# A change to a kernel

A Trainium2 kernel in Tile. Each change is traced through the code before it is run; then its result is given, and at the end why.

## The inputs

From the reference program:

~~~python
D_MODEL = 1024
BATCH = 1
SEQ = 2048
DEPTH = 1
DEC_BATCH = 1
DEC_SEQ = 32
PAST_LEN = 1024
CHUNK = 64
BAND_CHUNKS = 8
WINDOW_A = BAND_CHUNKS * CHUNK
H_A = 8
HD_A = 64
MAX_REL = 128
H_B = 4
DK_B = 64
DV_B = 128
GK_RANK = 16
GK_NORM = 16.0
GLA_BLOCK = 16
D_FF = 2816
CONV_W = 3
EPS = 1e-6
NEG_INF = -1e30
W_A = H_A * HD_A
W_BK = H_B * DK_B
W_BV = H_B * DV_B
IN_SIZES = (W_A, W_A, W_A, W_BK, W_BK, W_BV, W_BV, GK_RANK, D_MODEL, D_MODEL)
D_IN = 3 * W_A + 2 * W_BK + 2 * W_BV + GK_RANK + 2 * D_MODEL
kernel_name = 'hybrid_chunkband_gla_convffn_step'
_drawn_inputs = setup_inputs
def setup_inputs(seed: int = 0) -> dict:
    key = jax.random.key(seed)
    ks = jax.random.split(key, 26)
    kv_rows = min(WINDOW_A, PAST_LEN)
    def nrm(k, shape, scale):
        return jax.random.normal(k, shape, jnp.float32) * scale
    return {
        'x_prompt': nrm(ks[0], (BATCH, SEQ, D_MODEL), 1.0),
        'x_sample': nrm(ks[1], (DEC_BATCH, DEC_SEQ, D_MODEL), 1.0),
        'cache_k_a': nrm(ks[2], (DEPTH, DEC_BATCH, kv_rows, H_A, HD_A), 1.0),
        'cache_v_a': nrm(ks[3], (DEPTH, DEC_BATCH, kv_rows, H_A, HD_A), 1.0),
        'state_gla': nrm(ks[4], (DEPTH, DEC_BATCH, H_B, DK_B, DV_B), 1.0),
        'state_conv': nrm(ks[5], (DEPTH, DEC_BATCH, CONV_W - 1, 2 * D_FF), 1.0),
        'c_prompt': nrm(ks[6], (BATCH, D_MODEL), 1.0),
        'c_sample': nrm(ks[7], (DEC_BATCH, D_MODEL), 1.0),
        'w_ada': nrm(ks[8], (DEPTH, D_MODEL, 6 * D_MODEL), 0.5 * D_MODEL ** -0.5),
        'b_ada': nrm(ks[9], (DEPTH, 6 * D_MODEL), 0.01),
        'g_pre_mix': 1.0 + nrm(ks[10], (DEPTH, D_MODEL), 0.05),
        'g_post_mix': 1.0 + nrm(ks[11], (DEPTH, D_MODEL), 0.05),
        'g_pre_ffn': 1.0 + nrm(ks[12], (DEPTH, D_MODEL), 0.05),
        'g_post_ffn': 1.0 + nrm(ks[13], (DEPTH, D_MODEL), 0.05),
        'w_in': nrm(ks[14], (DEPTH, D_MODEL, D_IN), D_MODEL ** -0.5),
        'w_gk2': nrm(ks[15], (DEPTH, GK_RANK, W_BK), GK_RANK ** -0.5),
        'b_gk': nrm(ks[16], (DEPTH, W_BK), 0.1),
        'rel_bias': nrm(ks[17], (DEPTH, H_A, 2 * MAX_REL + 1), 0.5),
        'g_gla': 1.0 + nrm(ks[18], (DEPTH, DV_B), 0.05),
        'w_br_a': nrm(ks[19], (DEPTH, W_A, D_MODEL), W_A ** -0.5),
        'w_br_b': nrm(ks[20], (DEPTH, W_BV, D_MODEL), W_BV ** -0.5),
        'w_out': nrm(ks[21], (DEPTH, D_MODEL, D_MODEL), D_MODEL ** -0.5),
        'w_up': nrm(ks[22], (DEPTH, D_MODEL, 2 * D_FF), D_MODEL ** -0.5),
        'w_dw': nrm(ks[23], (DEPTH, CONV_W, 2 * D_FF), CONV_W ** -0.5),
        'b_dw': nrm(ks[24], (DEPTH, 2 * D_FF), 0.01),
        'w_down': nrm(ks[25], (DEPTH, D_FF, D_MODEL), D_FF ** -0.5),
    }
def setup_inputs(seed=0):
    import zlib
    import numpy as np
    out = dict(_drawn_inputs(seed))
    spreads = {}
    factors = {'g_post_mix': 4.072, 'g_post_ffn': 3.934, 'rel_bias': 3.326, 'g_gla': 3.955, 'b_dw': 8.0}
    for name, (base, spread) in spreads.items():
        noise = np.random.default_rng([zlib.crc32(name.encode()), seed]).standard_normal(out[name].shape)
        drawn = base * np.exp(spread * noise) if base else spread * noise
        out[name] = __import__('jax').numpy.asarray(drawn.astype(out[name].dtype))
    for name, factor in factors.items():
        out[name] = (out[name] * factor).astype(out[name].dtype)
    return out
~~~

## The kernel

This version passes the check below. Parts that the changes do not touch are left out, as marked.

~~~python
from contextlib import ExitStack
import numpy as np
import concourse.bass as bass
import concourse.tile as tile
from concourse import mybir
from concourse.masks import make_identity
from concourse._compat import with_exitstack
F32 = mybir.dt.float32
F32R = mybir.dt.float32r
U8 = mybir.dt.uint8
AF = mybir.ActivationFunctionType
OP = mybir.AluOpType
AX = mybir.AxisListType
PSUM = bass.MemoryType.PSUM
DRAM = bass.MemoryType.DRAM
D = 1024
KD = 8
TP, TS = 2048, 32
T = TP + TS
NT = 17
HA, HD = 8, 64
FF = 2816
MF = 22
EPS = 1e-6
NEG = -1e30
NCOL = 1552
NB = 416
ND = 260
WIN = 5136
def rows_of(t):
    return 128 if t < 16 else TS
def dap(ap, offset, dims):
    return bass.AP(tensor=ap.tensor, offset=ap.offset + offset, ap=dims)
def f32(ap):
    return ap.bitcast(F32)
def parts(c0, n):
    out = []
    if c0 < TP:
        out.append((0, min(n, TP - c0), 0))
    if c0 + n > TP:
        out.append((max(0, TP - c0), n, 1))
    return out
@with_exitstack
def encoder_step(ctx: ExitStack, tc: tile.TileContext, I, O):
    nc = tc.nc
    def pool(st, name, bufs=1, **kw):
        return st.enter_context(tc.tile_pool(name=name, bufs=bufs, reuse_waits="tile", **kw))
    def split(hi, lo, src, keep=False):
        i = nc.scalar.activation(hi, src, AF.Copy)
        if keep:
            tc.keep_in_program_order(i)
        nc.vector.tensor_sub(lo, src, f32(hi))
    def mm3(out, terms, first=True, last=True):
        n = len(terms)
        for i, (ah, al, bh, bl) in enumerate(terms):
            nc.tensor.matmul(out, ah, bh, start=first and i == 0, stop=False)
            nc.tensor.matmul(out, ah, bl, start=False, stop=False)
            nc.tensor.matmul(out, al, bh, start=False, stop=last and i == n - 1)
    ctx.enter_context(tc.manual_schedule(engines={mybir.EngineType.PE}))
    consts = pool(ctx, "consts")
    dram = ctx.enter_context(tc.tile_pool(name="dram", bufs=1, space=DRAM))
    ident = consts.tile([128, 128], F32, name="ident")
    make_identity(nc, ident)
    eps = consts.tile([128, 1], F32, name="eps")
    nc.vector.memset(eps, EPS)
    onef = consts.tile([128, 128], F32, name="onef")
    nc.vector.memset(onef, 1.0)
    ones = consts.tile([128, 128], F32R, name="ones")
    nc.vector.tensor_copy(ones, onef)
    mod = consts.tile([128, 6, KD, 2], F32, name="mod")
    bada = consts.tile([128, 6, KD], F32, name="bada")
    gch = consts.tile([128, 4, KD], F32, name="gch")
    sc = consts.tile([128, KD, 2], F32, name="sc")
    ct = consts.tile([128, KD, 2], F32, name="ct")
# ... lines 75 to 79 left out
    def ln_exp_table():
        tc.keep_in_program_order(nc.scalar.preload_act_table_set("natural_log_exp_and_others"))
    qs = dram.tile([HA, 128, T], F32, name="qs")
    ks = dram.tile([HA, 128, T], F32, name="ks")
    qbT = dram.tile([256, T], F32, name="qbT")
    kbT = dram.tile([256, T], F32, name="kbT")
    sgT = dram.tile([2048, T], F32, name="sgT")
    vn = dram.tile([T, NCOL], F32, name="vn")
    nbD = dram.tile([HA, 128, 256], F32, name="nbD")
    yaT = dram.tile([512, T], F32, name="yaT")
    ybT = dram.tile([512, T], F32, name="ybT")
    mbT = dram.tile([D, T], F32, name="mbT")
    x1T = dram.tile([D, T], F32, name="x1T")
    h2T = dram.tile([D, T], F32, name="h2T")
    def mod_finish(v, k0, n, src):
        ks_ = slice(k0, k0 + n)
        m = mod[:, v, ks_, :]
        nc.vector.tensor_add(m, src, bada[:, v, ks_].unsqueeze(2).to_broadcast([128, n, 2]))
        g = {1: 0, 2: 1, 4: 2, 5: 3}.get(v)
        if g is not None:
            gg = gch[:, g, ks_].unsqueeze(2).to_broadcast([128, n, 2])
            nc.vector.scalar_tensor_tensor(m, m, 1.0 if v in (1, 4) else 0.0, gg, op0=OP.add, op1=OP.mult)
    def rstd_bcast(pl, pps, tag, s, n, w, bufs=1):
        sh = pl.tile([128, w], F32R, name="sh", tag="sh")
        sl = pl.tile([128, w], F32R, name="sl", tag="sl")
        split(sh[:, :n], sl[:, :n], s)
        def finish():
            p = pps.tile([128, 512], F32, name="pst", tag=tag)
            nc.tensor.matmul(p[:, :n], ones, sh[:, :n], start=True, stop=False)
            nc.tensor.matmul(p[:, :n], ones, sl[:, :n], start=False, stop=True)
            r0 = pl.tile([128, w], F32, name="rst0", tag="sh")
            t = pl.tile([128, w], F32, name="rstt", tag="sl")
            r = pl.tile([128, w], F32, name="rstd", tag="rstd", bufs=bufs)
            nc.scalar.activation(r0[:, :n], p[:, :n], AF.Ln, bias=eps, scale=1.0 / D)
            nc.scalar.activation(r0[:, :n], r0[:, :n], AF.Exp, scale=-0.5)
            nc.vector.scalar_tensor_tensor(t[:, :n], p[:, :n], D * EPS, r0[:, :n], op0=OP.add, op1=OP.mult)
            nc.vector.scalar_tensor_tensor(t[:, :n], t[:, :n], -0.5 / D, r0[:, :n], op0=OP.mult, op1=OP.mult)
            nc.vector.scalar_tensor_tensor(r[:, :n], t[:, :n], 1.5, r0[:, :n], op0=OP.add, op1=OP.mult)
            return r[:, :n]
        return finish
    w_in = I["w_in"]
    TA = 4 * NB
    arena = pool(ctx, "arena")
    hA = [arena.tile([128, KD, TA], F32R, name=f"hA{x}") for x in range(2)]
    hB = []
    def h_at(x, k, c0, n):
        return hA[x][:, k, c0:c0 + n] if c0 < TA else hB[x][:, k, c0 - TA:c0 - TA + n]
# ... lines 127 to 129 left out
    def w_pieces(wp, c0, n, w, kp, wr=2):
        hi = wp.tile([128, KD, w], F32R, name="wh", tag="wh")
        lo = wp.tile([128, KD, w], F32R, name="wl", tag="wl")
        def piece(kk):
            raw = wp.tile([128, kp, w], F32, name="wr", tag="wr", bufs=wr)
            nc.sync.dma_start(raw[:, :, :n], dap(w_in, kk * 128 * WIN + c0, [[WIN, 128], [128 * WIN, kp], [1, n]]))
            nc.scalar.activation(hi[:, kk:kk + kp, :n], raw[:, :, :n], AF.Copy)
            nc.vector.tensor_sub(lo[:, kk:kk + kp, :n], raw[:, :, :n], f32(hi[:, kk:kk + kp, :n]))
        return (hi, lo), [lambda kk=kk: piece(kk) for kk in range(0, KD, kp)]
    def load_w(wp, c0, n, w, kp, wr=2):
        hl_, steps = w_pieces(wp, c0, n, w, kp, wr)
        for f in steps:
            f()
        return hl_
    def t_evac(stg, kind, c, b, p):
        cols = slice(NB * b, NB * b + NB)
        if kind in "qk":
            qh = stg.tile([128, NB], F32R, name="qh", tag="qh")
            ql = stg.tile([128, NB], F32R, name="ql", tag="ql")
# ... lines 149 to 158 left out
            if kind == "k" and a < NB * b + NB:
                kr = stg.tile([128, NB], F32, name="kr", tag="tx")
# ... lines 161 to 164 left out
        x = stg.tile([128, NB], F32, name="tx", tag="tx")
# ... lines 166 to 175 left out
    def t_terms(w, off, b, k):
        return (w[0][:, k, off:off + 128], w[1][:, k, off:off + 128], h_at(0, k, NB * b, NB), h_at(1, k, NB * b, NB))
    NH = 208
    late_w = {}
    with ExitStack() as st:
# ... lines 181 to 184 left out
        pp = pool(prep, "prep", side="right")
        ada_st = st.enter_context(ExitStack())
        pa = pool(ada_st, "ada")
        scp = pp.tile([128, KD, 32], F32, name="scp")
        nc.vector.memset(scp, 0.0)
        nc.vector.tensor_copy(scp[:, :, 0:2], sc)
        sel = pp.tile([128, 2], F32, name="sel")
# ... lines 192 to 194 left out
        XK = {}
        def prep_load(hb, q_=nc.sync):
            XK[hb] = []
            for k in range(0, KD, 4):
                x = pp.tile([128, 4, NH], F32, name="xk", tag="xk", bufs=5)
                q_.dma_start(x, dap(I["xT"], k * 128 * T + NH * hb, [[T, 128], [128 * T, 4], [1, NH]]))
                XK[hb].append(x)
        def prep_stats(hb, add):
            sq = pp.tile([128, 2, NH], F32, name="sq", tag="sq", bufs=2)
            for k in range(0, KD, 2):
                x = XK[hb][k // 4][:, k % 4:k % 4 + 2]
                if k == 0:
                    nc.scalar.activation(sq, x, AF.Square)
                    continue
                s2 = pp.tile([128, 2, NH], F32, name="sq2", tag="sq2")
                nc.scalar.activation(s2, x, AF.Square)
                add.tensor_add(sq, sq, s2)
            add.tensor_add(sq[:, 0], sq[:, 0], sq[:, 1])
            return lambda: rstd_bcast(pp, psx, "px", sq[:, 0], NH, NH, 2)
        def prep_apply(hb, r, ks_=range(KD)):
            for k in ks_:
                for a, e, s in parts(NH * hb, NH):
                    hi, lo = [h_at(x, k, NH * hb + a, e - a) for x in range(2)]
                    xs = XK[hb][k // 4][:, k % 4, a:e]
                    s1, s2 = mod[:, 1, k, s:s + 1], mod[:, 0, k, s:s + 1]
                    nc.vector.scalar_tensor_tensor(xs, xs, s1, r[:, a:e], op0=OP.mult, op1=OP.mult)
                    nc.scalar.activation(hi, xs, AF.Identity, bias=s2)
                    nc.vector.scalar_tensor_tensor(lo, xs, s2, f32(hi), op0=OP.add, op1=OP.subtract)
        PIECE = {}
        def ada_load(j, v):
            PIECE[j, v] = []
            for half in range(2):
                w = pa.tile([128, 4, 256], F32, name="wa", tag="wa", bufs=6)
                nc.sync.dma_start(w, dap(I["w_ada"], half * 512 * 6 * D + v * D + 256 * j,
                                         [[6 * D, 128], [128 * 6 * D, 4], [1, 256]]))
                PIECE[j, v].append(w)
        def ada(j, v):
            p = psx.tile([128, 512], F32, name="pm", tag="px")
            for k in range(KD):
                g = k % 4
                nc.tensor.matmul(p[32 * g:32 * g + 32, :256], scp[:, k, :], PIECE[j, v][k // 4][:, g],
                                 start=k < 4, stop=k >= 4)
            r = pp.tile([128, 256], F32, name="mr", tag="mr")
            nc.vector.tensor_copy(r, p[:, :256])
            def finish():
                for i in range(2):
                    nc.tensor.matmul(p[:, 256 + 2 * i:258 + 2 * i], r[:, 128 * i:128 * i + 128], sel,
                                     start=True, stop=True)
                mod_finish(v, 2 * j, 2, p[:, 256:260].rearrange("p (k s) -> p k s", s=2))
            return finish
# ... lines 245 to 250 left out
        w0, steps = zip(*[w_pieces(wp, c0, 256, 272, 2, 2) for _, c0 in first])
        def wave(b, ks_, ps, chunks=range(4)):
            for k in ks_:
                for i in chunks:
                    mm3(ps[i][:, :NB], [t_terms(w0[i // 2], 128 * (i % 2), b, k)], first=k == 0, last=k == KD - 1)
        def wave_tiles():
            return [psx.tile([128, 512], F32, name="px", tag="px") for _ in range(4)]
        def wave_evac(b, ps):
            for i in range(4):
                t_evac(stg, first[i // 2][0], i % 2, b, ps[i][:, :NB])
# ... lines 261 to 271 left out
        ps = wave_tiles()
        fins = {}
# ... lines 274 to 289 left out
        fins[2] = prep_stats(2, nc.gpsimd)
# ... lines 291 to 301 left out
        fins[3] = prep_stats(3, nc.gpsimd)
        wave(0, (2, ), ps)
        m1()
        m0 = ada(3, 1)
        prep_apply(0, r0, [4, 5])
        prep_apply(1, r1, [4, 5])
        wave(0, (3, ), ps)
        m0()
        m1 = ada(3, 0)
        r2 = fins.pop(2)()()
        wave(0, (4, ), ps)
        m1()
        prep_apply(0, r0, [6, 7])
        prep_apply(1, r1, [6, 7])
        prep_apply(2, r2)
        prep_load(5)
        wave(0, (5, ), ps)
        r3 = fins.pop(3)()()
        fins[4] = prep_stats(4, nc.gpsimd)
        prep_apply(3, r3)
        wave(0, (6, 7), ps)
        wave_evac(0, ps)
        ada_st.close()
        arena2 = pool(ar2, "arena2")
        hB.extend(arena2.tile([128, KD, NB], F32R, name=f"hB{x}") for x in range(2))
# ... lines 327 to 351 left out
        gg = wa.tile([128, 128], F32, name="gg")
        nc.sync.dma_start(gg, dap(I["g_gla"], 0, [[0, 128], [1, 128]]))
        def bias_tables():
            flip = wa.tile([128, 128], F32, name="flip")
# ... lines 356 to 358 left out
            cf = wa.tile([128, HA], F32, name="cf")
            nc.sync.dma_start(cf, dap(I["rel_rev"], 0, [[0, 128], [384, HA]]))
            for h in range(0, HA, 2):
                tr = wa.tile([128, 2, 256], F32, name="tr", tag="tr")
                nc.sync.dma_start(tr, dap(I["rel_rev"], h * 384, [[1, 128], [384, 2], [1, 256]]))
                yield
                p = psx.tile([128, 512], F32, name="pb", tag="px")
# ... lines 366 to 372 left out
        def mod_late(blk):
            acc = [wa.tile([128, 512], F32, name=f"acc{s}", tag=f"acc{s}") for s in range(2)]
            for k in range(KD):
                w = wa.tile([128, 512], F32, name="wa2", tag="wa2", bufs=2)
# ... lines 377 to 385 left out
            p = psx.tile([128, 512], F32, name="pw", tag="px")
# ... lines 387 to 391 left out
        def n_tile(c0, n, w, t):
            m = rows_of(t)
            p = psx.tile([128, 512], F32, name="pn", tag="px")
            mm3(p[:m, :n], [(h_at(0, k, 128 * t, m), h_at(1, k, 128 * t, m), w[0][:, k, :n], w[1][:, k, :n]) for k in range(KD)])
            x = stg.tile([128, 272], F32, name="nx", tag="nx")
# ... lines 397 to 410 left out
        def side():
            yield from bias_tables()
            for blk in range(4, 12):
                yield from mod_late(blk)
                yield
# ... lines 416 to 433 left out
    def dense(stg_, chunks, w, after):
        for x, (kind, c, c0) in enumerate(chunks):
            more = x + 1 < len(chunks)
            for i, b in enumerate(range(5) if more else (4, 0, 1, 2, 3)):
# ... lines 438 to 441 left out
                p = psm.tile([128, 512], F32, name="pm", tag="pm")
# ... lines 443 to 448 left out
    def pull(stream, n):
        for _ in range(n):
            next(stream, None)
    with ExitStack() as st:
# ... lines 453 to 458 left out
        cm = gp.tile([128, 640], F32R, name="cm")
        cmr = gp.tile([128, 640], F32, name="cmr", tag="E0")
        nc.sync.dma_start(cmr, I["cmat"])
        nc.vector.tensor_copy(cm, cmr)
        cmask = gp.tile([128, 128], U8, name="cmask")
        cmf = gp.tile([128, 128], F32, name="cmf", tag="qi0")
        nc.sync.dma_start(cmf, I["cmask"])
        nc.vector.tensor_copy(cmask, cmf)
        wgk = gp.tile([17, 256], F32, name="wgk")
        nc.sync.dma_start(wgk, I["wgk"])
        SBP, SBS = [], []
        for p in range(2):
            for x, sb in (("P", SBP), ("S", SBS)):
                s_ = gp.tile([128, 2, 128], F32, name=f"SB{x}{p}")
                nc.gpsimd.memset(s_, 0.0)
                sb.append(s_)
        qd = gp.tile([128, 2, 2, 256], F32, name="qbd")
        nc.vector.memset(qd, 0.0)
        at = gp.tile([128, 2, 2, 128], F32, name="att")
        nc.gpsimd.memset(at, 0.0)
        gl = gp.tile([17, 128], F32, name="glt")
        nc.vector.memset(gl, 1.0)
        def gla_chunk(c):
            SB = SBS if c == 16 else SBP
# ... lines 483 to 485 left out
            gk = gp.tile([128, 16], F32, name="gk", tag="gk", bufs=3)
            nc.sync.dma_start(gk[:n], vn[t0:t0 + n, 1536:1552])
            yield
            pz = pM.tile([128, 512], F32, name="pz", tag="pm")
# ... lines 490 to 492 left out
            vb = gp.tile([128, 512], F32, name="vb", tag="vb", bufs=2)
            nc.sync.dma_start(vb[:n], vn[t0:t0 + n, 512:1024])
            sg = gp.tile([128, 512], F32, name="sg", tag="sg", bufs=2)
            nc.sync.dma_start(sg[:n], vn[t0:t0 + n, 1024:1536])
            qk = gp.tile([128, 2, 2, 128], F32, name="qk", tag="qk", bufs=2)
            for x, src in enumerate((qbT, kbT)):
                nc.sync.dma_start(qk[:, x, :, :n], dap(src, t0, [[T, 128], [128 * T, 2], [1, n]]))
            pz = pM.tile([128, 512], F32, name="pz2", tag="pm")
            nc.tensor.matmul(pz[:n, :256], gl[:, :n], wgk, start=True, stop=True)
            z = pz[:n, :256]
            e1 = gp.tile([128, 256], F32, name="e1", tag="e1")
            u1 = gp.tile([128, 256], F32, name="u1", tag="u1")
# ... lines 505 to 511 left out
            ah = gp.tile([128, 256], F32R, name="ah", tag="ah")
            al = gp.tile([128, 256], F32R, name="al", tag="al")
            split(ah[:n], al[:n], u1[:n])
            yield
            EX, QI, KE, KD_ = [], [], [], []
            for p in range(2):
                E = gp.tile([128, 768], F32, name="E", tag=f"E{p}")
                sets = [(0, 256), (512, 640)] if sample else [(0, 320), (320, 640)]
                for a, e in sets:
                    ex = pE.tile([128, 512], F32, name="ex", tag="ex")
# ... lines 522 to 527 left out
                qi = gp.tile([128, 128], F32, name="qi", tag=f"qi{p}")
                ke = gp.tile([128, 128], F32, name="ke", tag=f"ke{p}")
                kd = gp.tile([128, 256], F32, name="kd", tag=f"kd{p}")
# ... lines 531 to 552 left out
            KN = []
            for p in range(2):
                kd = KD_[p]
                pa = pA.tile([128, 512], F32, name="pa", tag="pa")
# ... lines 557 to 569 left out
                pt = pM.tile([128, 512], F32, name="ptk", tag="pm")
                nc.tensor.transpose(pt[:n, 0:128], KE[p][:, :n], ident)
                kn = gp.tile([128, 128], F32, name="kn", tag=f"kn{p}")
# ... lines 573 to 575 left out
            po = pO.tile([128, 4, 128], F32, name="po", tag="po")
            for p in range(2):
                E = EX[p]
# ... lines 579 to 584 left out
                pu = pM.tile([128, 512], F32, name="pu", tag="pm")
# ... lines 586 to 595 left out
            ss = gp.tile([128, 12], F32, name="ss4", tag="ss4", bufs=2)
            y = gp.tile([128, 512], F32, name="y", tag="y")
# ... lines 598 to 608 left out
            pt = pM.tile([128, 4, 128], F32, name="pty", tag="pm")
            for h in range(4):
                nc.tensor.transpose(pt[:, h, :n], y[:n, 128 * h:128 * h + 128], ident[:n, :n])
            yt = gp.tile([128, 4, 128], F32, name="yt", tag="yt")
            nc.scalar.copy(yt[:, :, :n], pt[:, :, :n])
            nc.scalar.dma_start(dap(ybT, t0, [[T, 128], [128 * T, 4], [1, n]]), yt[:, :, :n])
        def state_io(SB, ext, store):
            for p in range(2):
                for j in range(2):
                    h = 2 * p + j
                    a, b = SB[p][64 * j:64 * j + 64, j, :], ext[64 * h:64 * h + 64, :]
                    if store:
                        nc.gpsimd.dma_start(b, a)
                    else:
                        nc.sync.dma_start(a, b)
# ... lines 624 to 626 left out
        def step(gen):
            if gen is not None:
                next(gen, None)
# ... lines 630 to 664 left out
    SEG = 348
    W = SEG + 2
    def area(a, at, k, n):
        return a[:, at:at + k * n].rearrange("p (k n) -> p k n", k=k)
    def gates_of(dp, b, m):
        sg = dp.tile([128, 2, ND], F32, name="sgd", tag="sgd", bufs=4)
        for x, (src, r0) in enumerate(((sgT, 128 * m), (mbT, 128 * m))):
            nc.sync.dma_start(sg[:, x], src[r0:r0 + 128, ND * b:ND * b + ND])
        return sg
    def block_loads(dp, b):
        hi = dp.tile([128, 4, ND], F32R, name="yh", tag="yh")
        lo = dp.tile([128, 4, ND], F32R, name="yl", tag="yl")
        raw = dp.tile([128, 4, ND], F32, name="yr", tag="yr")
        nc.sync.dma_start(raw, dap(yaT, ND * b, [[T, 128], [128 * T, 4], [1, ND]]))
        split(hi, lo, raw)
        return hi, lo, [gates_of(dp, b, m) for m in range(3)]
    with ExitStack() as st:
        stg = pool(st, "stgT", bufs=3)
# ... lines 683 to 688 left out
        KH, KL, V, NBT = {}, {}, {}, {}
        KB = 3
        S0_AT, S1_AT, L_AT, ST = 0.3, 0.45, 0.6, 1.0
        LATE = []
        def load_chunk(h, c):
            pair, j = divmod(h, 2)
            n = TS if c == 4 else 512
            if c == 4:
                kh = at_.tile([128, TS], F32R, name="kh4", tag="kh4")
                kl = at_.tile([128, TS], F32R, name="kl4", tag="kl4")
                vr = at_.tile([128, 1, 128], F32, name="vr4", tag="vr4")
            else:
                kh = at_.tile([128, 512], F32R, name="kh", tag="kh", bufs=KB)
                kl = at_.tile([128, 512], F32R, name="kl", tag="kl", bufs=KB)
                vr = at_.tile([128, 4, 128], F32, name="vr", tag="vr", bufs=KB)
            if c == 5:
                ck = at_.tile([128, 512], F32, name="ck", tag="P", bufs=4)
# ... lines 706 to 718 left out
            if c < 4:
                vs = at_.tile([128, 4, 2, 64], F32R, name="vs", tag="vs", bufs=KB)
                def values():
                    nc.scalar.activation(vs[:, :, 0, :], vr, AF.Copy)
                    nc.gpsimd.tensor_sub(vs[:, :, 1, :], vr, f32(vs[:, :, 0, :]))
                LATE.append(values)
            V[c] = (vr, vs)
        def load_bias(h):
            nb = at_.tile([128, 256], F32, name="nb", tag="nb", bufs=2)
            nc.sync.dma_start(nb, nbD[h])
            NBT[h] = nb
        def scores(h, i, q2, qc, keys, PN):
# ... lines 731 to 738 left out
            F = psF.tile([128, 512], F32, name="F", tag="F") if far else None
            N = PN[:, i % 2, :]
# ... lines 741 to 750 left out
            mx = at_.tile([128, 8], F32, name="mx", tag="mx", bufs=4)
            P = at_.tile([128, 640], F32, name="P", tag="P", bufs=4)
# ... lines 753 to 771 left out
        def unit(h, g):
# ... lines 773 to 776 left out
            q2 = at_.tile([128, 256], F32R, name="q2", tag="q2", bufs=3)
            if g == 8:
# ... lines 779 to 786 left out
                PN = psN.tile([128, 2, 256], F32, name="PN", tag="PN")
                P = scores(h, 16, q2, 0, keys, PN)
# ... lines 789 to 791 left out
            else:
# ... lines 793 to 799 left out
                PN = psN.tile([128, 2, 256], F32, name="PN", tag="PN")
# ... lines 801 to 817 left out
            py = psY.tile([128, 256], F32, name="py", tag="py")
            todo = []
            for x, (kt, use) in enumerate(steps):
                first, last = x == 0, x == len(steps) - 1
                pp_ = psP.tile([128, 2, 128], F32, name="pp", tag="pP")
                if g == 8:
                    kn = 128 if kt < 4 else TS
                    nc.tensor.transpose(pp_[:kn, 0, :TS], P[:TS, 128 * kt:128 * kt + kn], ident[:TS, :TS])
                    pt = at_.tile([128, 128], F32, name="pt", tag="pt", bufs=3)
                    nc.vector.tensor_copy(pt[:kn, :TS], pp_[:kn, 0, :TS])
                    todo.append([(py[0:64, :TS], vt[kt], pt[:kn, :TS], first, last)])
                else:
# ... lines 830 to 832 left out
                    if len(use) == 2:
                        pth = at_.tile([128, 2, 128], F32R, name="pth", tag="pth", bufs=3)
                        ptl = at_.tile([128, 2, 128], F32R, name="ptl", tag="ptl", bufs=3)
# ... lines 836 to 838 left out
                    else:
                        y = use[0]
                        pt = at_.tile([128, 128], F32, name="pt", tag="pt", bufs=3)
# ... lines 842 to 852 left out
            ya = at_.tile([64, 256], F32, name="ya", tag="ya", bufs=2)
# ... lines 854 to 856 left out
            else:
                yh = at_.tile([64, 256], F32, name="yh", tag="yh")
# ... lines 859 to 861 left out
        fA, fB = [[x.rearrange("p k t -> p (k t)") for x in h] for h in (hA, hB)]
        yb_ = [[area(a, c + 4 * NB * x, 4, NB) for x in range(2)]
               for a, c in [(fB[0], 0)] + [(fA[0], 8 * NB * b) for b in range(4)]]
        def k_tiles(*places):
            return [[a[:, c:c + D] for a, c in x] for x in zip(*places)]
        def both(a, c):
            return (a, c), (a, c + D)
        wa_ = k_tiles(*[both(fA[1], 2048 * k) for k in range(4)])
        wb_ = [[area(fB[1] if q == 0 else fA[1], 0 if q == 0 else 8192 + 2048 * (q - 1), 8, 256)[:, 4 * x:4 * x + 4]
                for x in range(2)] for q in range(3)]
        wb_.append([area(fA[1], 12288, 4, 256), area(fB[1], 2048, 4, 256)])
        wo_ = k_tiles(*[both(fA[0], 2048 * k) for k in range(4)], both(fA[1], 11200), both(fB[0], 0),
                      both(fB[1], 0), ((fA[0], 8192), (fB[0], 2048)))
        def load_half(w, src, k, half):
            cs = slice(512 * half, 512 * half + 512)
            raw = wt.tile([128, 512], F32, name="wr", tag="wr")
            nc.sync.dma_start(raw, src[128 * k:128 * k + 128, cs])
            split(w[0][k][:, cs], w[1][k][:, cs], raw)
        def load_wb(q):
            for k in (0, 2):
                raw = wt.tile([128, 2, 256], F32, name="wbr", tag="wr")
                nc.sync.dma_start(raw, dap(I["w_br_b"], k * 128 * D + 256 * q, [[D, 128], [128 * D, 2], [1, 256]]))
                split(wb_[q][0][:, k:k + 2], wb_[q][1][:, k:k + 2], raw)
        def raw_yb(b):
            out = []
            for k, tag in ((0, "wh"), (2, "wl")):
                raw = wt.tile([128, KD, 128], F32R, name="ybr", tag=tag)
                raw = f32(raw.rearrange("p a b -> p (a b)")[:, :2 * NB]).rearrange("p (k n) -> p k n", k=2)
                nc.sync.dma_start(raw, dap(ybT, k * 128 * T + NB * b, [[T, 128], [128 * T, 2], [1, NB]]))
                out.append(raw)
            return out
        def split_yb(b, raws):
            for k, raw in zip((0, 2), raws):
                split(yb_[b][0][:, k:k + 2], yb_[b][1][:, k:k + 2], raw)
        def ahead(i):
            if i == 1:
                yb0.append(raw_yb(0))
            elif i == 2:
                split_yb(0, yb0.pop())
            elif i == 3:
                load_wb(0)
        def branch_b():
            was = iter([(k, half) for half in range(2) for k in range(4)])
            for b in range(5):
                cols = slice(NB * b, NB * b + NB)
                for m in range(KD):
                    ms = slice(128 * m, 128 * m + 128)
                    if b == 0 and m in (0, 2, 4):
                        load_wb(m // 2 + 1)
                    if b < 4 and m == 2:
                        raws = raw_yb(b + 1)
                    if b < 4 and m == 4:
                        split_yb(b + 1, raws)
                    if (b, m) in ((1, 0), (1, 6), (2, 0), (2, 2), (2, 6), (3, 0), (3, 2), (3, 6)):
                        load_half(wa_, I["w_br_a"], *next(was))
                    tg = stg.tile([128, NB], F32, name="tg", tag="tx")
                    nc.sync.dma_start(tg, sgT[1024 + 128 * m:1024 + 128 * m + 128, cols])
                    p = psm.tile([128, 512], F32, name="pm", tag="pm")
                    wh, wl = [x[:, :, 128 * (m % 2):128 * (m % 2) + 128] for x in wb_[m // 2]]
                    for k in range(4):
                        mm3(p[:, :NB], [(wh[:, k], wl[:, k], yb_[b][0][:, k], yb_[b][1][:, k])],
                            first=k == 0, last=k == 3)
                        if k == 3:
                            nc.vector.scalar_tensor_tensor(tg, tg, 1.0, p[:, :NB], op0=OP.add, op1=OP.mult)
                            nc.sync.dma_start(mbT[ms, cols], tg)
                        yield
                        if b == 4 and k == 3:
                            load_half(wo_, I["w_out"], m // 2, m % 2)
        yb0 = []
        def fill():
            yield from dense(stg, [("g", i, 3088 + 128 * i) for i in range(16)], late_w.pop(1), ahead)
            yield from branch_b()
        filler = fill()
        units = [(h, g) for h in range(HA) for g in range(9)]
        left = 800 - 8
        us = [unit(*u) for u in units] + [None, None]
        def ustep(u):
            if u is not None:
                next(u)
        ustep(us[0])
# ... lines 942 to 969 left out
        mhl = pX.tile([128, 12 * W], F32R, name="mhl", tag="mhl")
        mh, ml = area(mhl, 0, KD, ND), area(mhl, KD * ND, KD, ND)
        fp0 = pool(ctx, "ff0", side="right")
        s1 = ctx.enter_context(ExitStack())
        dp = pool(s1, "dD1", side="right")
        loads = block_loads(dp, 0)
        pull(filler, 1 << 20)
# ... lines 977 to 980 left out
    s3 = ctx.enter_context(ExitStack())
    d3 = pool(s3, "dD3")
    ln_exp_table()
    def last_weights():
        for k in range(4, KD):
            for c in range(0, D, 256):
                raw = d3.tile([128, ND], F32, name="wq", tag="xD", bufs=3)
                nc.sync.dma_start(raw[:, :256], I["w_out"][128 * k:128 * k + 128, c:c + 256])
                split(wo_[0][k][:, c:c + 256], wo_[1][k][:, c:c + 256], raw[:, :256])
                yield
    def merge(b, loads, step, each=lambda: None):
        hi, lo, sgs = loads
        for m in range(KD):
            ms = slice(128 * m, 128 * m + 128)
            each()
            if m + 3 < KD:
                sgs.append(gates_of(dp, b, m + 3))
            sg = sgs[m]
            p = psX.tile([128, 512], F32, name="px", tag=f"x{m % 2}")
            mm3(p[:, :ND], [(wa_[0][k][:, ms], wa_[1][k][:, ms], hi[:, k], lo[:, k]) for k in range(4)])
            nc.vector.scalar_tensor_tensor(sg[:, 0], sg[:, 0], 1.0, p[:, :ND], op0=OP.add, op1=OP.mult)
            nc.gpsimd.tensor_add(sg[:, 0], sg[:, 0], sg[:, 1])
            nc.scalar.activation(mh[:, m], sg[:, 0], AF.Copy, scale=0.5)
            nc.vector.scalar_tensor_tensor(ml[:, m], sg[:, 0], 0.5, f32(mh[:, m]), op0=OP.mult, op1=OP.subtract)
            if m < KD - 2 and m % 2 == 0:
                step()
    def project(b, step):
        t0 = ND * b
        o = d3.tile([128, KD, ND], F32, name="oD", tag="oD", bufs=2)
        sa = d3.tile([128, ND], F32, name="sa", tag="sa")
        def mms(p, m, ks_):
            ms = slice(128 * m, 128 * m + 128)
            mm3(p[:, :ND], [(wo_[0][k][:, ms], wo_[1][k][:, ms], mh[:, k], ml[:, k]) for k in ks_],
                first=ks_[0] == 0, last=ks_[-1] == KD - 1)
        head = [psY.tile([128, 512], F32, name="po", tag="po") for _ in range(3)]
        for k in range(KD - 1):
            for m, p in enumerate(head):
                mms(p, m, [k])
        for m in range(KD):
# ... lines 1020 to 1022 left out
            else:
                p = psY.tile([128, 512], F32, name="po", tag="po")
# ... lines 1025 to 1028 left out
            else:
                sq = d3.tile([128, ND], F32, name="sqD", tag="sqD", bufs=2)
# ... lines 1031 to 1036 left out
    def norms(t0, o, fin):
        def load(m):
            xt = d3.tile([128, ND], F32, name="xD", tag="xD", bufs=3)
            nc.sync.dma_start(xt, I["xT"][128 * m:128 * m + 128, t0:t0 + ND])
            return xt
        xs = [load(m) for m in range(2)]
# ... lines 1043 to 1045 left out
        sa = d3.tile([128, ND], F32, name="sa2", tag="sa2")
        for m in range(KD):
# ... lines 1048 to 1055 left out
            else:
                sq = d3.tile([128, ND], F32, name="sqD", tag="sqD", bufs=2)
# ... lines 1058 to 1060 left out
            if m < KD - 1:
                yield
        fin = rstd_bcast(d3, psR, "pr", sa, ND, ND)
        yield
        yield
        r = fin()
        for m in range(KD):
            h2 = d3.tile([128, ND], F32, name="h2", tag="h2", bufs=2)
            for a, e, s in parts(t0, ND):
                nc.vector.scalar_tensor_tensor(h2[:, a:e], o[:, m, a:e], mod[:, 4, m, s:s + 1], r[:, a:e],
                                               op0=OP.mult, op1=OP.mult)
                nc.scalar.activation(h2[:, a:e], h2[:, a:e], AF.Identity, bias=mod[:, 3, m, s:s + 1])
            nc.sync.dma_start(h2T[128 * m:128 * m + 128, t0:t0 + ND], h2)
            if m % 2:
                yield
    NBLK = T // ND
    queue = []
    def step():
        while queue and next(queue[0], 1) == 1:
            queue.pop(0)
    rest = last_weights()
    def each():
        for _ in range(2):
            next(rest, None)
    for b in range(NBLK - 1):
        merge(b, loads, step, each)
        loads = block_loads(dp, b + 1)
        queue.append(project(b, step))
    merge(NBLK - 1, loads, step)
# ... lines 1090 to 1093 left out
    cw = fp0.tile([128, 44, 4], F32, name="cw")
    stT = fp0.tile([128, 44, 2], F32, name="stT")
    uc = fp0.tile([128, 44, 4], F32, name="uc")
# ... lines 1097 to 1099 left out
    WU = [[[area(fA[0], c + 1024 * (2 * x + y), KD, 128) for y in range(2)] for x in range(2)] for c in (9216, 4096)]
    WD = [[a[:, c + D * y:c + D * y + D] for y in range(2)]
          for a, c in ((fA[0], 0), (fA[0], 2048), (fA[1], 4 * KD * W))]
    ACT = [mhl[:, 2 * W * i:2 * W * i + 2 * W].rearrange("p (y w) -> p y w", y=2) for i in range(6)]
    def load_seg(i):
        t0, n = segs[i]
        last = t0 + n == T
        hi, lo = H2[i % 2]
        w = 2 + n + (2 if last else 0)
        def load(k):
            raw = fp0.tile([128, W], F32, name="h2r", tag="h2r", bufs=4)
# ... lines 1111 to 1122 left out
        def steps():
            raws = [load(k) for k in range(3)]
            yield
            for k in range(KD):
                if k + 3 < KD:
                    raws.append(load(k + 3))
                nc.scalar.activation(hi[:, k, :w], raws[k][:, :w], AF.Copy)
                sub = nc.gpsimd if i < 2 and k % 2 else nc.vector
                sub.tensor_sub(lo[:, k, :w], raws[k][:, :w], f32(hi[:, k, :w]))
                yield
# ... lines 1133 to 1136 left out
    def load_up():
        for m in ups:
            for x in range(2):
                raw = fp.tile([128, KD, 128], F32, name="wur", tag="wur", bufs=2)
                nc.sync.dma_start(raw, dap(I["w_up"], x * FF + 128 * m, [[2 * FF, 128], [128 * 2 * FF, KD], [1, 128]]))
                RU.append((raw, WU[m % 2][x]))
            break
    def split_up(keep=False):
        if RU:
            raw, w = RU.pop(0)
            split(w[0], w[1], raw, keep)
    def load_down():
        for m in downs:
            raw = fp.tile([128, D], F32, name="wdr", tag="wdr", bufs=2)
            nc.sync.dma_start(raw, I["w_down"][128 * m:128 * m + 128, :])
            RD.append((m, raw))
            break
    def split_down():
        m, raw = RD.pop(0)
        DW[m] = w = WD[nwd[0] % 4]
        nwd[0] += 1
        split(w[0], w[1], raw)
    def conv_outputs(p, c, o):
        nc.vector.tensor_copy(p[:, o:o + 2], stT[:, c, :])
        nc.vector.tensor_copy(uc[:, c, 0:2], p[:, o - 2:o])
        nc.vector.tensor_copy(uc[:, c, 2:4], p[:, o + TS:o + TS + 2])
# ... lines 1163 to 1165 left out
    def up(m, si, H, side=lambda: None):
        hi, lo, t0, n, last = H[si]
        ys = []
        o = n - 2
        for x in range(2):
            c = m + MF * x
            wh, wl = WU[m % 2][x]
            p = psX.tile([128, 512], F32, name="px", tag=f"x{x}")
# ... lines 1174 to 1176 left out
            y = fp.tile([128, W], F32, name=f"y{x}", tag=f"y{x}", bufs=2)
# ... lines 1178 to 1190 left out
    def down(g, si, H, side=lambda: None):
        ms = (2 * g, 2 * g + 1)
        final = g == MF // 2 - 1
        hi, lo, t0, n, last = H[si]
        o = n - 2
        ac = ACC[si]
        for m in range(KD):
            cs = slice(128 * m, 128 * m + 128)
            p = psY.tile([128, 512], F32, name="po", tag="po")
# ... lines 1200 to 1205 left out
            if final:
                if m == 0:
                    sa = f2.tile([128, W], F32, name="saF", tag="saF")
                    nc.scalar.activation(sa[:, :o], ac[:, m, :o], AF.Square)
                else:
                    sq = f2.tile([128, W], F32, name="sqF", tag="sqF", bufs=3)
# ... lines 1212 to 1218 left out
    def token_cols(t0, o, last):
        if last:
            e = TP - t0
            return [(0, e, t0, 0), (e + 2, o, TP, 1)]
        return [(0, o, t0, 0)]
    def post(fin, ac, o, t0, last):
        cols = token_cols(t0, o, last)
        def rows(dst, m):
            return [dap(dst, 128 * m * T + t, [[T, 128], [128 * T, 2], [1, e - a]]) for a, e, t, s in cols]
        def x1_load(m):
            x1 = f2.tile([128, 2, W], F32, name="x1", tag="x1", bufs=4)
            for (a, e, t, s), src in zip(cols, rows(x1T, m)):
                nc.sync.dma_start(x1[:, :, a:e], src)
            return x1
        xs = [x1_load(m) for m in range(0, KD, 2)]
        for _ in range(4):
# ... lines 1235 to 1237 left out
        for _ in range(2):
# ... lines 1239 to 1251 left out
    def stepper(q, n=1):
        def run():
            for _ in range(n):
                while q and next(q[0], 1) == 1:
                    q.pop(0)
        return run
    hq = []
    hstep = stepper(hq)
    H = []
# ... lines 1261 to 1266 left out
    hq.insert(1, (split_up(True) for _ in range(2)))
    def first():
        step()
        hstep()
# ... lines 1271 to 1273 left out
    for sb in range(3):
        def side():
            if sb == 0:
                step()
            hstep()
            stepper(pending)()
        for m in range(MF):
# ... lines 1281 to 1285 left out
            if m < MF - 1:
# ... lines 1287 to 1290 left out
                if sb == 0 and m == 2:
# ... lines 1292 to 1296 left out
                    ACC = [f2.tile([128, KD, W], F32, name=f"acc{i}") for i in range(2)]
                    more = f2.tile([128, 4 * W], F32R, name="act2")
                    WD.append([fA[0][:, 8192:8192 + D], f2.tile([128, D], F32R, name="wd3")])
# ... lines 1300 to 1314 left out
        H = nH
# ... lines 1316 to 1323 left out
    def level(w):
        mid = t // (2 * w) * (2 * w) + w
        return np.where(t >= mid, (s >= mid) & (s <= t), (s > t) & (s < mid))
# ... lines 1327 to 1331 left out
_OUTS = {"yT": (1024, 2080), "k_aT": (512, 544), "v_a": (544, 512), "gla_prompt": (256, 128),
         "gla_sample": (256, 128), "conv": (128, 44, 4)}
def kernel(**inputs):
# ... lines 1335 to 1353 left out
    arrays, I, O = {}, {}, {}
    for k, v in h.items():
        v = np.ascontiguousarray(v)
        arrays[f"in_{k}_dram"] = v
        I[k] = nc.dram_tensor(f"in_{k}_dram", v.shape, mybir.dt.from_np(v.dtype), kind="ExternalInput").ap()
    for k, shape in _OUTS.items():
        O[k] = nc.dram_tensor(f"out_{k}_dram", shape, F32, kind="ExternalOutput").ap()
# ... lines 1361 to 1372 left out
~~~

## The check

Each version is built for the chip and then run in the instruction-level simulator with its race detector on. The run must end, and the outputs must be finite and agree with the reference within bounds. A version can fail by a data race, a semaphore race, a deadlock, NaN or inf, wrong values, a read of memory that it has not written, or a refusal by the build. The simulator fills memory that was never written with NaN and refuses most reads of bytes that still belong to an earlier tile. Tile gives a tile its slot at its first write; tiles of one tag take their slots in the order in which the code first writes them, while other ready work may be reordered; a deadlock over slots is found when the kernel is built.

## Change 1, to the kernel above

~~~diff
--- before.py
+++ after.py
@@ -193,10 +193,11 @@
         for j in (2, 3):
             nc.vector.tensor_add(sel, sel, ident[:, 32 * j:32 * j + 2])
         XK = {}
+        POOL = {2: (1, 3, 5, 7)}
         def prep_load(hb, q_=nc.sync):
             XK[hb] = []
             for k in range(0, KD, 4):
-                x = pp.tile([128, 4, NH], F32, name="xk", tag="xk", bufs=5)
+                x = pp.tile([128, 4, NH], F32, name="xk", tag="xk", bufs=6)
                 q_.dma_start(x, dap(I["xT"], k * 128 * T + NH * hb, [[T, 128], [128 * T, 4], [1, NH]]))
                 XK[hb].append(x)
         def prep_stats(hb, add):
@@ -211,13 +212,21 @@
                 add.tensor_add(sq, sq, s2)
             add.tensor_add(sq[:, 0], sq[:, 0], sq[:, 1])
             return lambda: rstd_bcast(pp, psx, "px", sq[:, 0], NH, NH, 2)
+        def prep_scale(hb):
+            for k in POOL.get(hb, ()):
+                for a, e, s in parts(NH * hb, NH):
+                    xs = XK[hb][k // 4][:, k % 4, a:e]
+                    nc.gpsimd.tensor_scalar(xs, xs, mod[:, 1, k, s:s + 1], 1.0, op0=OP.mult, op1=OP.mult)
         def prep_apply(hb, r, ks_=range(KD)):
             for k in ks_:
                 for a, e, s in parts(NH * hb, NH):
                     hi, lo = [h_at(x, k, NH * hb + a, e - a) for x in range(2)]
                     xs = XK[hb][k // 4][:, k % 4, a:e]
                     s1, s2 = mod[:, 1, k, s:s + 1], mod[:, 0, k, s:s + 1]
-                    nc.vector.scalar_tensor_tensor(xs, xs, s1, r[:, a:e], op0=OP.mult, op1=OP.mult)
+                    if k in POOL.get(hb, ()):
+                        nc.gpsimd.tensor_mul(xs, xs, r[:, a:e])
+                    else:
+                        nc.vector.scalar_tensor_tensor(xs, xs, s1, r[:, a:e], op0=OP.mult, op1=OP.mult)
                     nc.scalar.activation(hi, xs, AF.Identity, bias=s2)
                     nc.vector.scalar_tensor_tensor(lo, xs, s2, f32(hi), op0=OP.add, op1=OP.subtract)
         PIECE = {}
@@ -307,6 +316,7 @@
         prep_apply(1, r1, [4, 5])
         wave(0, (3, ), ps)
         m0()
+        prep_scale(2)
         m1 = ada(3, 0)
         r2 = fins.pop(2)()()
         wave(0, (4, ), ps)
@@ -316,10 +326,12 @@
         prep_apply(2, r2)
         prep_load(5)
         wave(0, (5, ), ps)
-        r3 = fins.pop(3)()()
+        f3 = fins.pop(3)()
+        wave(0, (6, ), ps)
+        r3 = f3()
+        wave(0, (7, ), ps)
+        prep_apply(3, r3)
         fins[4] = prep_stats(4, nc.gpsimd)
-        prep_apply(3, r3)
-        wave(0, (6, 7), ps)
         wave_evac(0, ps)
         ada_st.close()
         arena2 = pool(ar2, "arena2")
@@ -671,12 +683,15 @@
         for x, (src, r0) in enumerate(((sgT, 128 * m), (mbT, 128 * m))):
             nc.sync.dma_start(sg[:, x], src[r0:r0 + 128, ND * b:ND * b + ND])
         return sg
-    def block_loads(dp, b):
-        hi = dp.tile([128, 4, ND], F32R, name="yh", tag="yh")
-        lo = dp.tile([128, 4, ND], F32R, name="yl", tag="yl")
-        raw = dp.tile([128, 4, ND], F32, name="yr", tag="yr")
-        nc.sync.dma_start(raw, dap(yaT, ND * b, [[T, 128], [128 * T, 4], [1, ND]]))
-        split(hi, lo, raw)
+    def block_loads(dp, b, operand=None):
+        if operand is None:
+            hi = dp.tile([128, 4, ND], F32R, name="yh", tag="yh")
+            lo = dp.tile([128, 4, ND], F32R, name="yl", tag="yl")
+            raw = dp.tile([128, 4, ND], F32, name="yr", tag="yr")
+            nc.sync.dma_start(raw, dap(yaT, ND * b, [[T, 128], [128 * T, 4], [1, ND]]))
+            split(hi, lo, raw)
+        else:
+            hi, lo = operand
         return hi, lo, [gates_of(dp, b, m) for m in range(3)]
     with ExitStack() as st:
         stg = pool(st, "stgT", bufs=3)
@@ -872,6 +887,7 @@
         wb_.append([area(fA[1], 12288, 4, 256), area(fB[1], 2048, 4, 256)])
         wo_ = k_tiles(*[both(fA[0], 2048 * k) for k in range(4)], both(fA[1], 11200), both(fB[0], 0),
                       both(fB[1], 0), ((fA[0], 8192), (fB[0], 2048)))
+        ya_ = area(fA[0], 8192, 4, ND), area(fB[0], 2048, 4, ND)
         def load_half(w, src, k, half):
             cs = slice(512 * half, 512 * half + 512)
             raw = wt.tile([128, 512], F32, name="wr", tag="wr")
@@ -882,22 +898,22 @@
                 raw = wt.tile([128, 2, 256], F32, name="wbr", tag="wr")
                 nc.sync.dma_start(raw, dap(I["w_br_b"], k * 128 * D + 256 * q, [[D, 128], [128 * D, 2], [1, 256]]))
                 split(wb_[q][0][:, k:k + 2], wb_[q][1][:, k:k + 2], raw)
-        def raw_yb(b):
+        def raw_y(src, n, b):
             out = []
             for k, tag in ((0, "wh"), (2, "wl")):
                 raw = wt.tile([128, KD, 128], F32R, name="ybr", tag=tag)
-                raw = f32(raw.rearrange("p a b -> p (a b)")[:, :2 * NB]).rearrange("p (k n) -> p k n", k=2)
-                nc.sync.dma_start(raw, dap(ybT, k * 128 * T + NB * b, [[T, 128], [128 * T, 2], [1, NB]]))
+                raw = f32(raw.rearrange("p a b -> p (a b)")[:, :2 * n]).rearrange("p (k n) -> p k n", k=2)
+                nc.sync.dma_start(raw, dap(src, k * 128 * T + n * b, [[T, 128], [128 * T, 2], [1, n]]))
                 out.append(raw)
             return out
-        def split_yb(b, raws):
+        def split_y(y, raws):
             for k, raw in zip((0, 2), raws):
-                split(yb_[b][0][:, k:k + 2], yb_[b][1][:, k:k + 2], raw)
+                split(y[0][:, k:k + 2], y[1][:, k:k + 2], raw)
         def ahead(i):
             if i == 1:
-                yb0.append(raw_yb(0))
+                yb0.append(raw_y(ybT, NB, 0))
             elif i == 2:
-                split_yb(0, yb0.pop())
+                split_y(yb_[0], yb0.pop())
             elif i == 3:
                 load_wb(0)
         def branch_b():
@@ -909,9 +925,13 @@
                     if b == 0 and m in (0, 2, 4):
                         load_wb(m // 2 + 1)
                     if b < 4 and m == 2:
-                        raws = raw_yb(b + 1)
+                        raws = raw_y(ybT, NB, b + 1)
                     if b < 4 and m == 4:
-                        split_yb(b + 1, raws)
+                        split_y(yb_[b + 1], raws)
+                    if b == 4 and m == 1:
+                        raws = raw_y(yaT, ND, 0)
+                    if b == 4 and m == 5:
+                        split_y(ya_, raws)
                     if (b, m) in ((1, 0), (1, 6), (2, 0), (2, 2), (2, 6), (3, 0), (3, 2), (3, 6)):
                         load_half(wa_, I["w_br_a"], *next(was))
                     tg = stg.tile([128, NB], F32, name="tg", tag="tx")
@@ -933,7 +953,7 @@
             yield from branch_b()
         filler = fill()
         units = [(h, g) for h in range(HA) for g in range(9)]
-        left = 800 - 8
+        left = 800 - 6
         us = [unit(*u) for u in units] + [None, None]
         def ustep(u):
             if u is not None:
@@ -972,7 +992,7 @@
         fp0 = pool(ctx, "ff0", side="right")
         s1 = ctx.enter_context(ExitStack())
         dp = pool(s1, "dD1", side="right")
-        loads = block_loads(dp, 0)
+        loads = block_loads(dp, 0, ya_)
         pull(filler, 1 << 20)
     mix.close()
     psX = pool(ctx, "psX", bufs=2, space=PSUM)
@@ -982,17 +1002,21 @@
     d3 = pool(s3, "dD3")
     ln_exp_table()
     def last_weights():
+        raws = []
+        for k in range(4, KD):
+            if k % 2 == 0:
+                raw = d3.tile([128, KD, ND], F32, name="wq", tag="oD", bufs=2).rearrange("p k n -> p (k n)")
+            raws.append(raw[:, D * (k % 2):D * (k % 2) + D])
+            nc.sync.dma_start(raws[-1], I["w_out"][128 * k:128 * k + 128, :])
         for k in range(4, KD):
             for c in range(0, D, 256):
-                raw = d3.tile([128, ND], F32, name="wq", tag="xD", bufs=3)
-                nc.sync.dma_start(raw[:, :256], I["w_out"][128 * k:128 * k + 128, c:c + 256])
-                split(wo_[0][k][:, c:c + 256], wo_[1][k][:, c:c + 256], raw[:, :256])
+                split(wo_[0][k][:, c:c + 256], wo_[1][k][:, c:c + 256], raws[k - 4][:, c:c + 256])
                 yield
-    def merge(b, loads, step, each=lambda: None):
+    def merge(b, loads, step, each=lambda m: None):
         hi, lo, sgs = loads
         for m in range(KD):
             ms = slice(128 * m, 128 * m + 128)
-            each()
+            each(m)
             if m + 3 < KD:
                 sgs.append(gates_of(dp, b, m + 3))
             sg = sgs[m]
@@ -1014,6 +1038,7 @@
                 first=ks_[0] == 0, last=ks_[-1] == KD - 1)
         head = [psY.tile([128, 512], F32, name="po", tag="po") for _ in range(3)]
         for k in range(KD - 1):
+            next(rest, None)
             for m, p in enumerate(head):
                 mms(p, m, [k])
         for m in range(KD):
@@ -1063,13 +1088,16 @@
         fin = rstd_bcast(d3, psR, "pr", sa, ND, ND)
         yield
         yield
+        yield
+        yield
         r = fin()
         for m in range(KD):
             h2 = d3.tile([128, ND], F32, name="h2", tag="h2", bufs=2)
+            mul = nc.gpsimd if m % 2 else nc.vector
+            mul.tensor_mul(h2, o[:, m], r)
             for a, e, s in parts(t0, ND):
-                nc.vector.scalar_tensor_tensor(h2[:, a:e], o[:, m, a:e], mod[:, 4, m, s:s + 1], r[:, a:e],
-                                               op0=OP.mult, op1=OP.mult)
-                nc.scalar.activation(h2[:, a:e], h2[:, a:e], AF.Identity, bias=mod[:, 3, m, s:s + 1])
+                nc.scalar.activation(h2[:, a:e], h2[:, a:e], AF.Identity, bias=mod[:, 3, m, s:s + 1],
+                                     scale=mod[:, 4, m, s:s + 1])
             nc.sync.dma_start(h2T[128 * m:128 * m + 128, t0:t0 + ND], h2)
             if m % 2:
                 yield
@@ -1079,9 +1107,10 @@
         while queue and next(queue[0], 1) == 1:
             queue.pop(0)
     rest = last_weights()
-    def each():
-        for _ in range(2):
-            next(rest, None)
+    def each(m):
+        if m >= 2:
+            for _ in range(2):
+                next(rest, None)
     for b in range(NBLK - 1):
         merge(b, loads, step, each)
         loads = block_loads(dp, b + 1)
~~~

### Trace

1. The hunks in order:
 - `POOL`, and `xk` goes from `bufs=5` to `bufs=6` (4·208·4 = 3328 bytes more per partition in `prep`).
 - `prep_scale`, and a Pool multiply in `prep_apply` for hb 2 at k 1, 3, 5, 7.
 - `prep_scale(2)` is placed after `m0()`. `f3`/`r3`, the waves, `prep_apply(3)` and `prep_stats(4)` are reordered (tags `sh`, `sl`, `px`, `sq`, `rstd`).
 - `block_loads` takes a ready operand. `ya_` aliases `hA[0]` and `hB[0]`.
 - `raw_y`/`split_y` are generalised, with new calls at b 4, m 1 and m 5 (tags `wh`, `wl`). `left` becomes 794.
 - `last_weights` stages in tag `oD` instead of `xD`. `each(m)` starts at m 2, and `project` pulls `rest`.
 - `norms` has two more yields, a multiply split over Pool and Vector, and an ACTIVATE with pointer scale and bias.

2. `prep_scale(2)`: does `mod[:, 1, k]` exist for k 7? `m0 = ada(3, 1)` finishes through `mod_finish(v, 2 * j, 2, ...)`, which writes k 6 and 7 of v 1. `m0()` stands directly before `prep_scale(2)`. k 1, 3 and 5 belong to j 0, 1, 2; k 4 and 5 are already consumed by `prep_apply(0, r0, [4, 5])`. For k 1 and 3 the calls lie partly in left-out lines, but `wave(0, (3, ), ps)` has already used the operands made from them.

3. Would scaling in place spoil the statistics? `fins[2] = prep_stats(2, nc.gpsimd)` squares XK[2] earlier in the text, so the scale is a tracked write after read. The range is `parts(416, 208)` = one part (0, 208, 0). The result is x·s1, then `tensor_mul(xs, xs, r)`, then bias s2, the same formula as before. `lo` subtracts hi from xs + s2, also unchanged. All Pool operands (`xk`, `mod`, `rstd`) are in SBUF, so the Trainium skill's ban on Pool touching PSUM is not met. The Pool scale and the later Pool multiply work on the same partitions of `xk`, and `xk` is a tracked tile, so Tile orders the second after the first.

4. Reordering at r3. `f3 = fins.pop(3)()` writes `sh` and `sl`. `wave(0, (6, ))` then runs on PE, followed by the two ones-matmuls in `f3()`, then wave 7. Does PE wait on something behind it? Wave 6 needs h columns 0..415 at k 6, written by `prep_apply(0, r0, [6, 7])` and `prep_apply(1, r1, [6, 7])` before it. `f3()` needs one `px` bank beside the four wave tiles, as before. `r0` reuses tag `sh` after the first matmul has read it. No other `rstd_bcast` is called between `f3`'s split and its finish, since only `wave(0, (6, ), ps)` stands between them.
 `sq` has two slots: the tile of hb 3 is read by the split before hb 4's tile is written. XK 3, 4, 5 make six tiles, one more than before could be held, so the change loosens waits. `prep_apply(3, r3)` feeds columns 624..831, which wave b 0 does not read.

5. Space: 3328 bytes more in `prep`. The pools around it are in left-out lines, so no total can be formed.

6. Where does `ya_` lie? hi is `fA[0]` 8192..9231 and lo is `fB[0]` 2048..3087, with sizes 13312 and 3328.
 - yb_[3] is `fA[0]` 6656..9983, last read at b 3.
 - yb_[4] is `fA[0]` 9984..13311, disjoint from `ya_`.
 - yb_[0] is `fB[0]` 0..3327, last read at b 0.
 - wo_ k 0..3 is `fA[0]` 0..8191, disjoint.
 - wo_ k 5 is `fB[0]` 0..2047, disjoint.
 - wo_ k 7 is `fA[0]` 8192..9215 and `fB[0]` 2048..3071, which overlaps.
 The split into `ya_` at b 4, m 5 follows every b 3 read in program order, and the arenas are tracked tiles.

7. Does wo_ k 7 overwrite `ya_` before `merge(0)` ends? `each(m)` pulls two for m 2..7, which is 12 pulls. There are four steps per k, so pulls 1..12 cover k 4, 5, 6. Pulls 13..16 are k 7, and come from `next(rest, None)` in `project`, which follows all of `merge(0)`. In the head loop they fall at k 0, 1, 2, 3. The head reads wo_ k 0..6 only, since `range(KD - 1)` ends at 6. k 4 was complete from the first merge, and k 7 is complete before the remaining products. `rest` is bound before the first call of `project`. The old timing would have overwritten the operand; this one lands one loop later.

8. Does yaT columns 0..259 exist when `raw_y(yaT, ND, 0)` is traced? The filler is 16·5·8 = 640 steps of `dense` (the count that matches `800`) plus 5·8·4 = 160. Block b 4, m 1 is entered on pull 640 + 128 + 4 + 1 = 773. The columns need unit (7, 0) and the first four of (7, 1), indices 63 and 64 of 72. With 794 pulls spread over 72 units, pull 773 falls near unit 70. The pipeline tail `[None, None]` suggests a lag of about two, so unit 64 is finished. The exact pacing is in left-out lines, but the margin is several units. The DRAM tile then orders the load after those stores.
 `split_y` is on pull 640 + 128 + 20 + 1 = 789, and in any case before `merge(0)`, because `pull(filler, 1 << 20)` drains the stream.

9. Tags `wh`/`wl`: the raw tile holds 1024 elements and 2·260 = 520 are used. The b 3 raws are split at b 3, m 4, before the new ones at b 4, m 1. `load_half` uses `wr`. The name `raws` is not overwritten between m 1 and m 5, because b 4 skips both `b < 4` branches.

10. `last_weights` in `oD`: 8·260 = 2080 elements, and the slices end at 2048. Tile A carries k 4 and 5, tile B k 6 and 7. The first `o` takes A, whose splits were traced in `merge(0)`. The second takes B, whose last read is in the first head loop. Could the first `o` be blocked? Its first write comes after the head, and A is already free.

11. `norms`: `o[:, m]`, `r` and `h2` are all [128, 260]. ACTIVATE computes func(scale·in + bias), as the Trainium skill's ScalarE page states, so the result is o·r·mod4 + mod3. `parts` covers every column: block 7 starts at 1820 and splits at 228. h2 is written whole before ACT reads it.

12. Two more yields: can `sh` or `pr` cross over between blocks? `sh`/`sl` are held from the split to `fin()`, now four yields. If the next `project` reached its own `rstd_bcast` inside that window, its `sh` would stand between this `sh` and this `r0`, and the slots could lock. `merge` gives three steps (m 0, 2, 4). The steps inside `project`, the bufs of `psR`, and the yields in the first part of `norms` are in left-out lines. The same applies to how far `norms` has come when `load_seg` reads h2T. The printed lines show no crossing; this remains the open risk.

13. Weighing: the riskiest new access is `ya_` over wo_ k 7. It closes with `if m >= 2` (12 pulls) together with `next(rest, None)` in `project`. The early read of yaT closes with pull 773 against unit 64. The open places are the yields of `norms` and the 3328 bytes. No printed line leads to a fault, so the forecast is a pass.

Verdict before the run: it passes the check (chance of passing: 77 in 100).

### Result

The version passed the check.

## Why change 1 passed

A near version read memory that it had not written, or went out of bounds:

~~~text
RuntimeError: Attempt to read data for sbuf tensor mod_73 (id: 10) accessed memory that's uninitialized
~~~

From that version to this one:

~~~diff
--- before.py
+++ after.py
@@ -194,5 +194,5 @@
             nc.vector.tensor_add(sel, sel, ident[:, 32 * j:32 * j + 2])
         XK = {}
-        POOL = {2: (2, 5)}
+        POOL = {2: (1, 3, 5, 7)}
         def prep_load(hb, q_=nc.sync):
             XK[hb] = []
@@ -212,9 +212,10 @@
                 add.tensor_add(sq, sq, s2)
             add.tensor_add(sq[:, 0], sq[:, 0], sq[:, 1])
+            return lambda: rstd_bcast(pp, psx, "px", sq[:, 0], NH, NH, 2)
+        def prep_scale(hb):
             for k in POOL.get(hb, ()):
                 for a, e, s in parts(NH * hb, NH):
                     xs = XK[hb][k // 4][:, k % 4, a:e]
                     nc.gpsimd.tensor_scalar(xs, xs, mod[:, 1, k, s:s + 1], 1.0, op0=OP.mult, op1=OP.mult)
-            return lambda: rstd_bcast(pp, psx, "px", sq[:, 0], NH, NH, 2)
         def prep_apply(hb, r, ks_=range(KD)):
             for k in ks_:
@@ -316,4 +317,5 @@
         wave(0, (3, ), ps)
         m0()
+        prep_scale(2)
         m1 = ada(3, 0)
         r2 = fins.pop(2)()()
~~~

The easiest break is the Pool scale reading `mod[:, 1, k]` before the modulation exists. `mod_finish(v, 2 * j, 2, ...)` writes two k per call, so k 7 of v 1 comes only from `m0 = ada(3, 1)` and its `m0()`. The code puts `prep_scale(2)` directly after that `m0()`, so k 1, 3, 5 and 7 are all written.

The near version ran the scale inside `prep_stats`, so at `fins[2] = prep_stats(2, nc.gpsimd)`, with `POOL = {2: (2, 5)}`. Its message names `mod_73` as uninitialized, which is the `mod` tile. The k is not named; likely it is 5, whose `ada(2, 1)` finishes in left-out lines. The rule comes from the message and the code: a dependency orders a read only after a write traced before it.

The second risk is `ya_` lying over wo_ k 7. In `merge(0)`, `if m >= 2` gives 12 pulls, four per k, so only k 4, 5 and 6 are split there. Pulls 13 to 16 are `next(rest, None)` in `project`, after the last read of `ya_`.

On a chip. No chip run of this version is shown, and a pass in the simulator leaves that open.

The trace in hindsight. The forecast was right. Step 2 decided it by placing `prep_scale(2)` behind the `m0()` that writes k 6 and 7; step 7 closed the other real risk with 12 pulls.

Step 2 has one false support: for k 1 and 3 it says "`wave(0, (3, ), ps)` has already used the operands made from them". That wave reads k 3 only; the finish for k 1 stands in left-out lines.

Step 5 (space), step 8 (unit 70 for pull 773, and the 8 yields per `dense` block) and step 12 (yields of `norms`) rested on left-out lines or an estimate. The pass settles these for the build and the simulator: the space fits, yaT is written in time, and the longer `norms` neither deadlocks nor gives wrong values.

To carry over. When an operation is moved ahead of the step that used to apply a scale, list for each index which call writes that scale, and check that the call is traced before the new read. When a new operand shares bytes with weights loaded by a paced generator, count the pulls up to the operand's last read.
